# A change to a kernel

A Trainium2 kernel in raw Bass. Each change is traced through the code before it is run; then its result is given, and at the end why.

## The inputs

From the reference program:

~~~python
D_MODEL = 1024
BATCH = 1
SEQ = 256
DEPTH = 2
MLA_HEADS = 8
MLA_NOPE = 64
MLA_ROPE = 32
MLA_V = 64
MLA_Q_RANK = 768
MLA_KV_RANK = 256
DSA_HEADS = 4
DSA_DIM = 64
IDX_HEADS = 8
IDX_DIM = 32
DSA_TOPK_MAX = 256
RET_HEADS = 4
RET_DK = 64
RET_DV = 64
RET_CHUNK = 128
D_FF = 4 * D_MODEL
ROPE_THETA = 10000.0
EPS = 1e-6
Q_BLOCK = 128
MIX_WIDTH = MLA_HEADS * MLA_V + DSA_HEADS * DSA_DIM + RET_HEADS * RET_DV
MLA_COLS = (MLA_Q_RANK, MLA_KV_RANK, MLA_ROPE)
DSA_COLS = (DSA_HEADS * DSA_DIM, DSA_DIM, DSA_DIM, IDX_HEADS * IDX_DIM, IDX_DIM, IDX_HEADS)
RET_COLS = (RET_HEADS * RET_DK, RET_HEADS * RET_DK, RET_HEADS * RET_DV, RET_HEADS * RET_DV)
SPLITS = MLA_COLS + DSA_COLS + RET_COLS
IN_WIDTH = sum(SPLITS)
DEPTH_2 = 1
ATT_PATTERNS = ((128, 1), (512, 4), (2048, 16))
N_ATT_GROUPS = 3
HEADS_PER_GROUP = 4
ATT_HEADS = N_ATT_GROUPS * HEADS_PER_GROUP
HEAD_DIM = 64
ATT_WIDTH = ATT_HEADS * HEAD_DIM
ATT_OUT_WIDTH = HEADS_PER_GROUP * HEAD_DIM
RWKV_HEADS = 8
def setup_inputs(seed=0):
    out = dict(first_inputs(seed))
    for name, value in second_inputs(seed + 1).items():
        if name != "x":
            out[name + "_2"] = value
    return out
def setup_inputs(seed=0):
    import zlib
    import numpy as np
    out = dict(_drawn_inputs(seed))
    spreads = {}
    factors = {'q_norm_gain_2': 3.31,
     'k_norm_gain_2': 5.541,
     'rwkv_ln_b_2': 4.073,
     'b_group_router_2': 56.13,
     'b_expert_router_2': 3.072}
    for name, (base, spread) in spreads.items():
        noise = np.random.default_rng([zlib.crc32(name.encode()), seed]).standard_normal(out[name].shape)
        drawn = base * np.exp(spread * noise) if base else spread * noise
        out[name] = jnp.asarray(drawn.astype(out[name].dtype))
    for name, factor in factors.items():
        out[name] = (out[name] * factor).astype(out[name].dtype)
    return out
~~~

## The kernel

This version passes the check below. Parts that the changes do not touch are left out, as marked.

~~~python
from contextlib import ExitStack
import numpy as np
import concourse.bass as bass
import concourse.mybir as mybir
from concourse.alu_op_type import AluOpType as ALU
F32 = mybir.dt.float32
F32R = mybir.dt.float32r
ACT = mybir.ActivationFunctionType
AX = mybir.AxisListType
def col_blocks(width):
    return [(c, min(512, width - c)) for c in range(0, width, 512)]
P = 128
SEQ, D = 256, 1024
# ... lines 14 to 46 left out
NE = EG * EPG
# ... lines 48 to 52 left out
SLOT = 4096
SLOTS = 4
# ... lines 55 to 58 left out
IN_BLOCKS = col_blocks(C_CQ) + [(C_CQ + c, w) for c, w in col_blocks(IN_W - C_CQ)]
class Units:
    def __init__(self, full, read_act, read_dve, plan):
        self.full, self.read = full, {"A": read_act, "V": read_dve}
        self.u, last, cnt = {}, {}, {"A": 0, "V": 0}
        for stage, i, bank, eng in plan:
# ... lines 65 to 70 left out
class UnitView:
    def __init__(self, units, eng, psum, turn=None):
# ... lines 73 to 82 left out
    def begin(self, key):
        prev = self.U.u[key][4]
        for eng in "AV":
            self._wait_count(eng, max((c for e, c in prev if e == eng), default=0))
        return self.bank(key)
    def _wait_count(self, eng, idx):
        if idx > self.seen[eng]:
            self.seen[eng] = idx
            self.e.wait_ge(self.U.read[eng], self._at(self.U.cnt[eng], idx))
# ... lines 92 to 95 left out
    def wait_full(self, key):
        if self.U.u[key][0] > self.seen["full"]:
            self.seen["full"] = self.U.u[key][0]
            self.e.wait_ge(self.U.full, self.full_count(key))
        return self.bank(key)
    def emptied_by(self, key, ins, eng):
        n, bank, want, idx, _ = self.U.u[key]
        self.emptied[eng] += 1
        assert want == eng and idx == self.emptied[eng], (key, want, eng, idx, self.emptied)
        ins.then_inc(self.U.read[eng], 1)
# ... lines 106 to 112 left out
        self.full, self.read = full, {"A": read_act, "V": read_dve}
        self.u, cnt, last = {}, {"A": 0, "V": 0}, {}
        for key, bank, eng in plan:
# ... lines 116 to 119 left out
        for key, bank, eng in plan:
# ... lines 121 to 124 left out
class RoundView:
    def __init__(self, units, eng, psum, body):
        self.U, self.e, self.ps, self.body = units, eng, psum, body
    def bank(self, key):
        return self.ps[:, self.U.u[key][1], :]
    def full_at(self, key, ago=0):
        return (self.body + (1 - ago)) * self.U.n + self.U.u[key][0]
    def begin(self, key):
        eng, idx, ago = self.U.u[key][4]
        self.e.wait_ge(self.U.read[eng], (self.body + (1 - ago)) * self.U.cnt[eng] + idx)
        return self.bank(key)
    def finish(self, key, ins):
        ins.then_inc(self.U.full, 1)
    def wait_full(self, key, ago=0):
        self.e.wait_ge(self.U.full, self.full_at(key, ago))
        return self.bank(key)
    def emptied_by(self, key, ins):
        ins.then_inc(self.U.read[self.U.u[key][2]], 1)
    def wait_emptied(self, key, ago=0):
        _, _, eng, idx, _ = self.U.u[key]
        self.e.wait_ge(self.U.read[eng], (self.body + (1 - ago)) * self.U.cnt[eng] + idx)
# ... lines 146 to 211 left out
def layer_plan():
    proj = interleave("proj", len(IN_BLOCKS) * T, (4, 5, 6, 7), "A")
# ... lines 214 to 240 left out
def layer_pieces():
# ... lines 242 to 246 left out
    ff1 = lambda b: [(("ff1", b, j), "PV"[j], ("ff1", 2 * b + j)) for j in range(2)]
# ... lines 248 to 330 left out
    for name, _, _ in pieces:
# ... lines 332 to 340 left out
EPT = 2
MOE_SLOTS = 3 * EPT
SLOTS_E = 64
PASSES = SEQ // SLOTS_E
TURNS = NE // EPT
# ... lines 346 to 366 left out
    before, mid = (i[:, None] <= i[None, :]), (i < P // 2)[:, None]
# ... lines 368 to 409 left out
def program(nc, io, out):
    tables = shape_tables()
    with ExitStack() as ctx:
        def sb(name, words, rows=P):
            return ctx.enter_context(nc.sbuf_tensor(name, [rows, words], F32))
        def sem(name):
            return ctx.enter_context(nc.semaphore(name))
# ... lines 417 to 428 left out
        turns_i = ctx.enter_context(nc.sbuf_tensor("turns_i", [P, 1], mybir.dt.int32))
        with ExitStack() as first_block:
            def first_sb(name, shape, dtype=F32R):
                return first_block.enter_context(nc.sbuf_tensor(name, [P] + shape, dtype))
# ... lines 433 to 441 left out
        with ExitStack() as moe_rounded:
            moe_rounded.enter_context(nc.sbuf_tensor("under_y", [P, 22016], F32))
# ... lines 444 to 446 left out
        with ExitStack() as projections:
            def second_sb(name, shape, dtype=F32R):
                return projections.enter_context(nc.sbuf_tensor(name, [P] + shape, dtype))
# ... lines 450 to 456 left out
        psum = ctx.enter_context(nc.psum_tensor("psum", [P, 8, 512], F32))
        def shared(name):
            o, w = shared_at[name]
            return shared_c[:, o:o + w]
# ... lines 461 to 466 left out
        ident, causal = shared("ident"), shared("causal")
# ... lines 468 to 471 left out
        proj = area(0, T * IN_W).rearrange("p (t w) -> p t w", t=T)
# ... lines 473 to 530 left out
        oT = hTs[:, 1024:2048].rearrange("p (k s) -> p k s", k=4)
# ... lines 532 to 545 left out
        moe_slot = [ring[:, s * SLOT:(s + 1) * SLOT] for s in range(SLOTS)] + [area(j * SLOT, SLOT) for j in range(2)]
# ... lines 547 to 575 left out
        LW = SplitWeights(layer_pieces(), LU, raw_loaded, sem("weights_hi"), {"P": sem("weights_lo_pool"), "V": sem("weights_lo_dve")},
# ... lines 577 to 598 left out
        PW = SplitWeights(second_pieces(), SU, raw2_loaded, sem("weights2_hi"), {"P": sem("weights2_lo"), "V": None},
# ... lines 600 to 635 left out
        EU = RoundUnits(sem("moe_unit_full"), sem("moe_emptied_act"), sem("moe_emptied_dve"), moe_plan())
        moe_loaded = [sem(f"moe_loaded{s}") for s in range(MOE_SLOTS)]
# ... lines 638 to 640 left out
        places_ready = sem("places_ready")
# ... lines 642 to 646 left out
        def second_weight(name):
            kind, b = name
            if kind == "att_out":
                return io["w_att_out_2"][0].rearrange("(k p) n -> p k n", p=P), HPG * ATT_E // P, D
            if kind == "rwkv_out":
                return io["w_rwkv_out_2"][0].rearrange("(k p) n -> p k n", p=P), RW_W // P, D
            return io["w_out_2"][0, :, b * 512:b * 512 + 512].rearrange("(k p) n -> p k n", p=P), KD, 512
        def second_piece(name):
            (k, w), o = second_shape(name), second_at_w[name]
            return io["second_w"][:, o:o + k * w], k, w
        def second_slot(name):
            _, k, w = second_weight(name)
# ... lines 659 to 662 left out
        def layer_weight(name, l):
            (k, w), o = layer_shape(name), layer_at[name]
            return io["layer_w"][l, :, o:o + k * w], k, w
        def piece_words(W, j):
            _, k, w = layer_weight(W.pieces[j][0], 0) if W is LW else second_piece(W.pieces[j][0])
# ... lines 668 to 673 left out
        def row(name):
            o, w = ROWS[name]
            return io["rows2"][0:1, o:o + w].to_broadcast([P, w])
        @block.sync
        def _(sp):
            sp.dma_start(shared_c[:], io["shared_c"]).then_inc(consts_loaded, 16)
            sp.dma_start(x, io["x"][0].rearrange("(t p) d -> p t d", p=P)).then_inc(x_loaded, 16)
            sp.dma_start(phase_c[:, 0:first_w], io["first_c"]).then_inc(consts_loaded, 16)
            with sp.Fori(0, DEPTH) as l:
                for j, (name, _, _) in enumerate(LW.pieces):
# ... lines 684 to 686 left out
            units = UnitView(SU, sp, psum)
            for e in "PV":
                sp.wait_ge(LW.lo[e], (DEPTH + 1) * len(LW.lo_order[e]))
            for j, (name, _, _) in enumerate(PW.pieces):
# ... lines 691 to 693 left out
                if j == RAWS2 - 1:
# ... lines 695 to 697 left out
                    sp.dma_start(bias_tab[0:BUCKETS, :], io["rel_bias_table_2"]).then_inc(bias_tab_loaded, 16)
                    sp.dma_start(bias_tab[BUCKETS:BUCKETS + ATT_H, :], io["shared_c"][0:ATT_H, 0:ATT_H]).then_inc(bias_tab_loaded, 16)
                    for i, n in enumerate(("q_gain", "k_gain")):
                        sp.dma_start(qk_gain[:, i, :, :].rearrange("p g e -> p (g e)"), row(n)).then_inc(qk_gain_loaded, 16)
                    sp.dma_start(lora_w[0:LORA_W, 0, :], io["rwkv_w_up_2"][0]).then_inc(lora_loaded, 16)
                    sp.dma_start(lora_w[LORA_W:P, 0, :], io["rwkv_a_up_2"][0]).then_inc(lora_loaded, 16)
                    sp.dma_start(lora_w[:, 1, :], io["rwkv_g_up_2"][0, 0:P, :]).then_inc(lora_loaded, 16)
                    sp.dma_start(lora_w[0:LORA_G - P, 2, :], io["rwkv_g_up_2"][0, P:LORA_G, :]).then_inc(lora_loaded, 16)
# ... lines 706 to 718 left out
            sp.dma_start(bias_m, bass.AP(bias_dram.tensor, 0, [[1, P], [384, ATT_H], [1, SEQ]])).then_inc(bias_loaded, 16)
            units.wait_full(("gate", PROJ_GATE - 1))
            for name, _ in SW.blocks:
# ... lines 722 to 724 left out
            def matrices(first_expert):
                for i, w in enumerate(("w_expert_gate_2", "w_expert_up_2", "w_expert_down_2")):
                    for j in range(EPT):
                        yield moe_slot[EPT * i + j], io[w][first_expert + j], EPT * i + j
            for dst, src, s in matrices(0):
                units.wait_full(SW.last[s] if s < SLOTS else ("oT", 1))
                sp.dma_start(dst, src).then_inc(moe_loaded[s], 16)
            sp.wait_ge(places_ready, 1)
            def next_matrices(first_expert, read, half):
                for dst, src, s in matrices(first_expert):
                    if s % EPT == 0:
                        read.wait_full((("gate", half), ("up", half), ("y", half, 1))[s // EPT])
                    sp.dma_start(dst, src).then_inc(moe_loaded[s], 16)
            next_matrices(EPT, RoundView(EU, sp, psum, 0), 0)
            with sp.Fori(1, sp.value_load(turns_i[0:1, 0:1], min_val=TURNS // 2, max_val=TURNS // 2 * PASSES)) as body:
                next_matrices(body % (TURNS // 2) * (2 * EPT), RoundView(EU, sp, psum, body - 1), 1)
                next_matrices(body % (TURNS // 2) * (2 * EPT) + EPT, RoundView(EU, sp, psum, body), 0)
            sp.wait_ge(moe_done, 1)
            sp.dma_start(out[0].rearrange("(t p) d -> p t d", p=P), x).then_inc(out_stored, 16)
            sp.wait_ge(out_stored, 16)
        def bridge(pe, units, key, n):
            bank = units.begin(key)
            for _ in range(n):
                pe.matmul(bank[:, 0:SEQ], ident, shared("causal")[:, 0:SEQ], start=True, stop=True)
        def transposes(pe, units, stage, src):
            for j in range(4):
                bank = units.begin((stage, j))
                for kk in range(2):
                    for t in range(T):
                        k = 2 * j + kk
                        ins = pe.transpose(bank[:, kk * SEQ + t * P:kk * SEQ + (t + 1) * P],
                                           src[:, t, k * P:(k + 1) * P], ident)
                units.finish((stage, j), ins)
# ... lines 758 to 764 left out
        def _(pe):
            pe.wait_ge(consts_loaded, 32)
            def split_products(W, units, h, weight, turn):
# ... lines 768 to 771 left out
                def arrived(name):
                    j = W.index[name]
                    _, k, w = weight(name)
                    W.wait_lo(pe, j, turn)
                    return [W.part(j, which, k * w).rearrange("p (k n) -> p k n", k=k) for which in range(2)]
                def read(name, ins):
                    if W.pieces[W.index[name]][2] is None:
                        ins.then_inc(W.used, 1)
                def part(stage, name, cols, first_k, first, last, h=h):
# ... lines 781 to 790 left out
                    read(name, ins)
                return product, arrived, read, part
# ... lines 793 to 795 left out
            with pe.Fori(0, DEPTH) as l:
                units = UnitView(LU, pe, psum, l)
                product, arrived, read, part = split_products(LW, units, hTp, lambda name: layer_weight(name, l), l)
                def project_in(b, i):
                    part("proj", ("in", b, i), [(T * b, slice(0, IN_BLOCKS[b][1]))], 4 * i, i == 0, i == 1)
# ... lines 801 to 825 left out
                def turn_probs(g):
                    probs_ready.wait(pe, g + 1, l)
                    bank = units.begin(("PT", g))
                    for c in range(len(GROUPS[g][2]) * (GROUPS[g][1] + 1)):
                        ins = pe.transpose(bank[:, c * P:(c + 1) * P], scores[g % 2][:, c * P:(c + 1) * P], ident)
                    units.finish(("PT", g), ins)
                def attend_values(g):
# ... lines 833 to 835 left out
                    for j, h in enumerate(heads):
                        for s in range(t + 1):
                            c = j * (t + 1) + s
                            v = proj[:, s, C_AV:C_AV + DSA_E] if dsa else kv[:, s, h, NOPE:NOPE + MLA_V]
# ... lines 840 to 842 left out
                def turn_mix(j):
                    bank = units.begin(("mixT", j))
                    src = (mix_mla, mix_rest)[j // 2]
                    for kk in range(2):
                        for t in range(T):
                            k = 2 * (j % 2) + kk
                            ins = pe.transpose(bank[:, kk * SEQ + t * P:kk * SEQ + (t + 1) * P], src[:, t, k * P:(k + 1) * P], ident)
                    units.finish(("mixT", j), ins)
                def project_out(c, i, t, ks, last_of_piece=False):
                    w = arrived(("out", c, i))
                    key = ("wout", T * c + t)
                    bank = units.begin(key) if i == 1 and ks[0] == 0 else units.bank(key)
                    for k in ks:
                        ins = product(bank, [hTp[:, which, 4 * i + k, t * P:(t + 1) * P] for which in range(2)],
                                      [x_[:, k, :] for x_ in w], i == 1 and k == 0, i == 0 and k == 3)
                    if i == 0 and ks[-1] == 3:
                        units.finish(key, ins)
                    if last_of_piece:
                        read(("out", c, i), ins)
                bridge(pe, units, ("tr1", 0), 18)
                xn_ready.wait(pe, T, l)
                transposes(pe, units, "tr1", xn)
                bridge(pe, units, ("proj", 0), 9)
                units.wait_emptied(*(("tr1", j) for j in range(4)))
                for b in range(3):
                    project_in(b, 0)
                    project_in(b, 1)
                idx_roped.wait(pe, 1, l)
                for t in range(T):
                    bank = units.begin(("idxT", t))
                    for c in range(2):
                        pe.transpose(bank[:, c * P:(c + 1) * P], proj[:, t, C_QI + c * P:C_QI + (c + 1) * P], ident)
                    ins = pe.transpose(bank[:, 2 * P:3 * P], ki4[:, t, :, :].rearrange("p c e -> p (c e)"), ident)
# ... lines 876 to 878 left out
                for t in range(T):
                    bank = units.begin(("dsaT", t))
                    for c in range(2):
                        pe.transpose(bank[:, c * P:(c + 1) * P], proj[:, t, C_AQ + c * P:C_AQ + (c + 1) * P], ident)
                    pe.transpose(bank[:, 2 * P:3 * P], kd[:, t, :, :].rearrange("p c e -> p (c e)"), ident)
                    ins = pe.transpose(bank[0:QK, 3 * P:4 * P], proj[:, t, C_KR - NOPE:C_KR + ROPE], ident)
# ... lines 885 to 894 left out
                transposes(pe, units, "tr2", xn)
                project_in(5, 1)
                ret_roped.wait(pe, 1, l)
                for t in range(T):
                    bank = units.begin(("retT", t))
                    for c in range(4):
                        ins = pe.transpose(bank[:, c * P:(c + 1) * P], proj[:, t, C_RQ + c * P:C_RQ + (c + 1) * P], ident)
                    units.finish(("retT", t), ins)
                units.wait_emptied(*(("tr2", j) for j in range(4)))
# ... lines 904 to 918 left out
                units.wait_emptied(("proj", 5 * T), ("proj", 5 * T + 1))
                for t in range(T):
                    bank = units.begin(("retO", t))
                    for h in range(RET_H):
                        mine = [i for i, u in enumerate(RET_UNITS) if (u[0], u[2]) == (t, h % 2)]
                        for i in mine:
                            s = RET_UNITS[i][1]
                            ins = pe.matmul(bank[:, h * RET_E:(h + 1) * RET_E], ret_s[i][:, h // 2 * P:(h // 2 + 1) * P],
                                            proj[:, s, C_RV + h * RET_E:C_RV + (h + 1) * RET_E],
# ... lines 928 to 942 left out
                for j in range(4):
                    t, c0 = j // 2, 4 * (j % 2)
                    bank = units.begin(("mlaT", j))
                    for c in range(4):
                        ins = pe.transpose(bank[0:QK, c * P:(c + 1) * P], q[:, t, c0 + c, :], ident)
                    units.finish(("mlaT", j), ins)
                for j in range(4):
# ... lines 950 to 952 left out
                    for c in range(4):
                        ins = pe.transpose(bank[0:QK, c * P:(c + 1) * P], kv[:, t, c0 + c, 0:QK], ident)
# ... lines 955 to 959 left out
                for g in range(N_DSA, NG + 2):
# ... lines 961 to 965 left out
                    if n == 1:
                        units.wait_emptied(("mixT", 2), ("mixT", 3))
# ... lines 968 to 978 left out
                units.wait_emptied(*(("O", g) for g in range(NG)))
                turn_mix(1)
                units.wait_emptied(("mixT", 0))
                project_out(0, 0, 0, (0, 1))
                project_out(0, 0, 1, (0, 1))
                units.wait_emptied(("mixT", 1))
                project_out(0, 0, 0, (2, 3))
                project_out(0, 0, 1, (2, 3), True)
                for t in range(T):
                    project_out(1, 0, t, range(4), t == T - 1)
                bridge(pe, units, ("tr3", 0), 13)
                xn_ready.wait(pe, 3 * T, l)
                transposes(pe, units, "tr3", xn)
                bridge(pe, units, ("ff1", 0), 4)
                units.wait_emptied(*(("tr3", j) for j in range(4)))
                def ff1(b):
                    for j in range(2):
                        w = arrived(("ff1", b, j))
                        bank = units.begin(("ff1", 2 * b + j))
                        for f in range(2):
                            for k in range(KD):
                                ins = product(bank[:, f * SEQ:(f + 1) * SEQ], [part[:, k, f * P:(f + 1) * P] for part in w],
                                              [hTp[:, which, k, :] for which in range(2)], k == 0, k == KD - 1)
                        units.finish(("ff1", 2 * b + j), ins)
                def ff2(b):
                    hid_ready.wait(pe, 2 * b + 2, l)
                    for i in range(2):
# ... lines 1006 to 1015 left out
                        read(("ff2", b, i), ins)
                for b in range(FFB):
                    ff1(b)
# ... lines 1019 to 1021 left out
            units = UnitView(SU, pe, psum)
            def weights(name):
                s, i = SW.where[name]
                pe.wait_ge(slot_loaded[s], 16 * i)
                return second_slot(name)
            _, _, _, part2 = split_products(PW, units, hTp2, second_piece, 0)
            def project(stage, blocks):
                for b, (_, w) in enumerate(blocks):
                    for i in range(4):
                        part2(stage, (stage, b, i), [(T * b, slice(0, w))], 2 * i, i == 0, i == 3)
            bridge(pe, units, ("tr1", 0), 28)
            pe.wait_ge(xn2_ready, T)
            transposes(pe, units, "tr1", xn2)
            units.wait_emptied(*(("tr1", j) for j in range(4)))
            project("rw", RW_BLOCKS)
            pe.wait_ge(second_c_loaded, 16)
            pe.wait_ge(bias_tab_loaded, 32)
            bank, r = units.begin(("bias", 0)), slice(0, BUCKETS + ATT_H)
            units.finish(("bias", 0), pe.matmul(bank[0:ATT_H, 0:384], bias_tab[r, :], second("bucket_hot")[r, :],
                                                start=True, stop=True))
            project("qkv", QKV_BLOCKS)
            pe.wait_ge(lora_in, 1)
            for t in range(T):
                bank = units.begin(("loraT", t))
                pe.transpose(bank[:, 0:P], pf[:, t, C_XW:C_XG], ident)
                pe.transpose(bank[:, P:2 * P], pf[:, t, C_XG:C_XG + P], ident)
                units.finish(("loraT", t), pe.transpose(bank[0:LORA_G - P, 2 * P:3 * P], pf[:, t, C_XG + P:RW_IN], ident))
# ... lines 1049 to 1058 left out
            project("gate", GATE_BLOCKS)
            pe.wait_ge(bias_loaded, 16)
            pe.wait_ge(qk_ready, 1)
            for j in range(6):
                bank = units.begin(("qkT", j))
                for c in range(2):
                    for t in range(T):
                        col = j // 3 * ATT_W + (2 * (j % 3) + c) * P
                        ins = pe.transpose(bank[:, c * SEQ + t * P:c * SEQ + (t + 1) * P], qkv[:, t, col:col + P], ident)
                units.finish(("qkT", j), ins)
            units.wait_emptied(*(("qkT", j) for j in range(6)))
            for i in range(NA + 2):
                if i < NA:
# ... lines 1072 to 1074 left out
                    per_bank = 512 // SEQ if t else GRP
                    for g0 in range(0, GRP, per_bank):
                        g1 = min(g0 + per_bank, GRP)
                        pe.matmul(bank[:, g0 * nk:g1 * nk].rearrange("p (g k) -> p g k", k=nk), second("flip"),
                                  bias_m[:, g0 * HPG + hg:(g1 - 1) * HPG + hg + 1:HPG, SEQ - nk:SEQ], start=True, stop=False)
# ... lines 1080 to 1084 left out
                if 1 <= i <= NA:
# ... lines 1086 to 1088 left out
                    for c in range(GRP * (t + 1)):
                        ins = pe.transpose(bank[:, c * P:(c + 1) * P], att_s[(i - 1) % 2][:, c * P:(c + 1) * P], ident)
# ... lines 1091 to 1112 left out
            for t in range(T):
                pe.wait_ge(scaled, t + 1)
                for j, src in enumerate((bufA, bufB, bufK, bufR)):
                    bank = units.begin(("rwT", 4 * t + j))
                    for c in range(PAIRS):
                        ins = pe.transpose(bank[:, c * P:(c + 1) * P], src[:, t, c * P:(c + 1) * P], ident)
# ... lines 1119 to 1121 left out
            for k in range(2):
                for t in range(T):
                    ins = pe.transpose(bank[:, k * SEQ + t * P:k * SEQ + (t + 1) * P], att[:, t, k * P:(k + 1) * P], ident)
# ... lines 1125 to 1131 left out
            for t in range(T):
# ... lines 1133 to 1143 left out
                for i in range(len(LEVELS)):
                    for par in range(2):
# ... lines 1146 to 1148 left out
                        else:
                            units.wait_emptied(("TX", 8 * n + i - 1))
                            bank = units.begin(("TT", 8 * n + i))
                            for c in range(PAIRS):
                                ins = pe.transpose(bank[:, c * P:(c + 1) * P], m["T"][:, c, :], ident)
# ... lines 1154 to 1196 left out
                        if t:
                            ins = pe.matmul(o, rwT[3][r, c, tok], state[r, c, :], start=False, stop=True)
                    units.finish(("OUT", n), ins)
                if t == 0:
                    bank = units.begin(("state", 0))
                    for c in range(PAIRS):
                        o, cols = bank[:, c * P:(c + 1) * P], slice(c * P, (c + 1) * P)
                        pe.matmul(o, bufB[:, 0, cols], rw_u[:, 2 * c:2 * c + 2, :].rearrange("p h e -> p (h e)"), start=True, stop=False)
                        ins = pe.matmul(o, bufK[:, 0, cols], pf[:, 0, C_V + c * P:C_V + (c + 1) * P], start=False, stop=True)
                    units.finish(("state", 0), ins)
            bridge(pe, units, ("oT", 0), 18)
            pe.wait_ge(o_ready, 1)
            for j in range(2):
                bank = units.begin(("oT", j))
                for kk in range(2):
                    for t in range(T):
                        k = 2 * j + kk
                        ins = pe.transpose(bank[:, kk * SEQ + t * P:kk * SEQ + (t + 1) * P], bufA[:, t, k * P:(k + 1) * P], ident)
                units.finish(("oT", j), ins)
            w = weights(("rwkv_out", 0))
            units.wait_emptied(("oT", 0), ("oT", 1))
            for u in range(2 * T):
                t, c = u // 2, u % 2
                token_major(pe, units, ("yrw", u), lambda k: oT[:, k, t * P:(t + 1) * P], w[:, :, c * 512:(c + 1) * 512])
            bridge(pe, units, ("mixT", 0), 6)
            pe.wait_ge(mixed, 1)
            transposes(pe, units, "mixT", gates[:, :, 0:D])
            units.wait_emptied(*(("mixT", j) for j in range(4)))
            for c in range(2):
                w = weights(("out", c))
                for t in range(T):
                    token_major(pe, units, ("wout", T * c + t), lambda k: hT[:, k, t * P:(t + 1) * P], w)
            bridge(pe, units, ("tr2", 0), 10)
            pe.wait_ge(xn2_ready, 2 * T)
            transposes(pe, units, "tr2", xn2)
            units.wait_emptied(*(("tr2", j) for j in range(4)))
            pe.wait_ge(route_loaded, 48)
            for t in range(T):
                token_major(pe, units, ("route", t), lambda k: hT[:, k, t * P:(t + 1) * P], w_route)
            pe.wait_ge(fills_ready, 1)
            units.wait_emptied(*(("route", t) for t in range(T)))
            final = UnitView(FU, pe, psum)
            for u in range(2 * T):
# ... lines 1240 to 1248 left out
            half = lambda j: slice(j * SLOTS_E, (j + 1) * SLOTS_E)
            def gather(i, par):
                for kk in range(4):
                    k = 4 * i + kk
                    for t in range(T):
                        ins = pe.matmul(psum[:, 6 + i, kk * P:(kk + 1) * P], xn2[:, t, k * P:(k + 1) * P],
# ... lines 1255 to 1265 left out
            pe.sem_inc(EU.full, EU.n)
            pe.wait_ge(y_zero, 1)
            pe.wait_ge(places_ready, 1)
            bodies = pe.value_load(turns_i[0:1, 0:1], min_val=TURNS // 2, max_val=TURNS // 2 * PASSES)
            with pe.Fori(0, bodies) as body:
                units = RoundView(EU, pe, psum, body)
                def arrived(s, k, h):
                    pe.wait_ge(moe_loaded[s], body * 32 + (16 * h + 16))
                    return moe_slot[s].rearrange("p (k n) -> p k n", k=k)
                for h in range(2):
                    units.wait_emptied(("gx", 1 - h, 1), 1 - h)
                    for i, stage in enumerate(("gate", "up")):
                        w = [arrived(EPT * i + j, KD, h) for j in range(EPT)]
                        bank = units.begin((stage, h))
                        for k in range(KD):
                            for j in range(EPT):
                                ins = pe.matmul(bank[half(j), :], xe[h][:, k, half(j)], w[j][:, k, :], start=(k == 0), stop=(k == KD - 1))
                        units.finish((stage, h), ins)
                    pe.wait_ge(take_ready, body * 2 + (2 + h))
# ... lines 1285 to 1287 left out
                    units.wait_emptied(("up", h))
                    bank = units.begin(("hT", h))
                    for f in range(D_EXP // P):
                        ins = pe.transpose(bank[:, f * P:(f + 1) * P], hid[:, f * P:(f + 1) * P], ident)
# ... lines 1292 to 1296 left out
                    for i, a in enumerate((give[h], take[h])):
                        for t in range(T):
                            ins = pe.transpose(bank[:, i * SEQ + t * P:i * SEQ + (t + 1) * P], a[:, t, :, :].rearrange("p j n -> p (j n)"), ident)
                    units.finish(("gt", h), ins)
                    w = [arrived(2 * EPT + j, D_EXP // P, h) for j in range(EPT)]
                    units.wait_emptied(("hT", h))
                    for c in range(2):
                        bank = units.begin(("y", h, c))
                        for f in range(D_EXP // P):
                            for j in range(EPT):
                                ins = pe.matmul(bank[half(j), :], hidT[:, f, half(j)], w[j][:, f, c * 512:(c + 1) * 512],
                                                start=(f == 0), stop=(f == D_EXP // P - 1))
                        units.finish(("y", h, c), ins)
            units = RoundView(EU, pe, psum, bodies)
# ... lines 1311 to 1315 left out
        def sums_of_squares(act, parts, ready):
            for rows, scratch, c, _ in parts:
                act.activation(scratch, rows, ACT.Square, accum_out=sumsq[:, c:c + 1])
            act.drain()
            for _, _, c, width in parts:
                ins = act.activation(std[:, c:c + 1], sumsq[:, c:c + 1], ACT.Sqrt, bias=eps_c, scale=1.0 / width)
            ins.then_inc(ready, 1)
        def act_transposed(act, units, stage, gain):
            for j in range(0, 4, 2):
                bank = units.wait_full((stage, j))
                for kk in range(2):
                    k = 2 * j + kk
                    ins = act.activation(hT[:, k, :], bank[:, kk * SEQ:(kk + 1) * SEQ], ACT.Copy, scale=gain(k))
                units.emptied_by((stage, j), ins, "A")
        def dve_transposed(dve, units, stage, gain):
            for j in range(1, 4, 2):
                bank = units.wait_full((stage, j))
                for kk in range(2):
                    k = 2 * j + kk
                    ins = dve.tensor_scalar(hT[:, k, :], bank[:, kk * SEQ:(kk + 1) * SEQ], gain(k), None, ALU.mult)
                units.emptied_by((stage, j), ins, "V")
        def high_transposed(act, units, stage, gain, h, ready, js=range(4)):
            for j in js:
                bank = units.wait_full((stage, j))
                for kk in range(2):
                    k, g = 2 * j + kk, gain(2 * j + kk)
                    src = bank[:, kk * SEQ:(kk + 1) * SEQ]
                    ins = act.activation(h[:, 0, k, :], src, ACT.Copy, **({} if g is None else {"scale": g}))
                ins.then_inc(ready.sem, 1)
        def low_transposed(dve, units, stage, nth, gain, h, ready, turn, js=range(4), before=0):
            for i, j in enumerate(js):
                bank = units.wait_full((stage, j))
                ready.wait(dve, 4 * nth + before + i + 1, turn)
                for kk in range(2):
                    k, g = 2 * j + kk, gain(2 * j + kk)
                    src, hi, lo = bank[:, kk * SEQ:(kk + 1) * SEQ], h[:, 0, k, :].bitcast(F32), h[:, 1, k, :]
# ... lines 1352 to 1367 left out
        def _(act):
# ... lines 1369 to 1371 left out
            act.activation(eye_r[:], ident, ACT.Copy)
            act.activation(causal_r[:], causal, ACT.Copy).then_inc(rounded_set, 1)
            with act.Fori(0, DEPTH) as l:
                units = UnitView(LU, act, psum, l)
# ... lines 1376 to 1382 left out
                act.dma_start(gains[:], io["gains"][l]).then_inc(gains_loaded, 16)
# ... lines 1384 to 1386 left out
                high_transposed(act, units, "tr1", gain(G_MIX), hTp, hT_hi)
                def empty_proj(b):
                    c, w = IN_BLOCKS[b]
                    for t in range(T):
                        copy_out(("proj", T * b + t), proj[:, t, c:c + w], w)
# ... lines 1392 to 1429 left out
                units.wait_emptied(*(("proj", T * b + t) for t in range(T) for b in (2, 3)))
                sums_of_squares(act, [(proj[:, t, C_CQ:C_CKV], xn[:, t, 0:Q_RANK], t, Q_RANK) for t in range(T)] +
                                [(proj[:, t, C_CKV:C_RQ], xn[:, t, Q_RANK:D], T + t, KV_RANK) for t in range(T)], std_ready.sem)
# ... lines 1433 to 1438 left out
                for t in range(T):
                    bank = units.wait_full(("proj", 5 * T + t))
# ... lines 1441 to 1508 left out
            act.dma_start(gains[:, 0:2 * KD], io["gains2"]).then_inc(gains2_loaded, 16)
            act.dma_start(phase_c[:], io["second_c"]).then_inc(second_c_loaded, 16)
# ... lines 1511 to 1538 left out
            for b, (c, w) in enumerate(GATE_BLOCKS):
                while_projecting("gate", b, lambda: [empty(("gate", T * b + t), gates[:, t, c:c + w], w, ACT.Sigmoid) for t in range(T)])
# ... lines 1541 to 1597 left out
            for j in range(2):
                empty(("oT", j), oT[:, 2 * j:2 * j + 2, :].rearrange("p k s -> p (k s)"), 512)
            for j in range(4):
                empty(("mixT", j), hT[:, 2 * j:2 * j + 2, :].rearrange("p k s -> p (k s)"), 512)
            units.wait_emptied(("wout", 2 * T - 1))
            sums_of_squares(act, x_rows(), std2_ready)
            act_transposed(act, units, "tr2", gain2(KD))
# ... lines 1605 to 1613 left out
            act.wait_ge(places_ready, 1)
            act.sem_inc(EU.read["A"], EU.cnt["A"])
# ... lines 1616 to 1619 left out
            bodies = act.value_load(turns_i[0:1, 0:1], min_val=TURNS // 2, max_val=TURNS // 2 * PASSES)
            with act.Fori(0, bodies) as body:
                units = RoundView(EU, act, psum, body)
                for h in range(2):
                    bank = units.wait_full(("gate", h))
                    units.emptied_by(("gate", h), act.activation(silu_g, bank, ACT.Silu))
# ... lines 1626 to 1628 left out
                    act.activation(gate_rows, bank[:, 0:SEQ], ACT.Copy, accum_out=gate_slot)
                    act.drain()
                    units.emptied_by(("gt", h), act.activation(takeT[:], bank[:, SEQ:2 * SEQ], ACT.Copy))
# ... lines 1632 to 1649 left out
        def heads_of(c0, c1, e):
            return proj[:, :, c0:c1].rearrange("p t (h e) -> p t h e", e=e)
        @block.gpsimd
        def _(pool):
            pool.wait_ge(consts_loaded, 32)
            pool.sem_inc(LW.lo["P"], len(LW.lo_order["P"]))
            with pool.Fori(0, DEPTH) as l:
                units = UnitView(LU, pool, psum, l)
# ... lines 1658 to 1661 left out
                def wait_columns(c0, c1):
                    units.wait_emptied(*(("proj", T * b + t) for t in range(T)
# ... lines 1664 to 1668 left out
                for t in range(T):
                    ins = pool.tensor_copy(kd[:, t, :, :], proj[:, t, None, C_AK:C_KR].to_broadcast([P, 2, DSA_E]))
# ... lines 1671 to 1675 left out
            units = UnitView(SU, pool, psum)
# ... lines 1677 to 1682 left out
            pool.dma_start(w_route[:, :, 0:EG], io["w_group_router_2"][0].rearrange("(k p) n -> p k n", p=P)).then_inc(route_loaded, 16)
            pool.dma_start(w_route[:, :, EG:], io["w_expert_router_2"][0].rearrange("(k p) n -> p k n", p=P)).then_inc(route_loaded, 16)
# ... lines 1685 to 1691 left out
            eye = ident.unsqueeze(1).to_broadcast([P, PAIRS, P])
# ... lines 1693 to 1695 left out
                pool.tensor_tensor(m["TT"], m["NT"], second("level1T").unsqueeze(1).to_broadcast([P, PAIRS, P]), ALU.mult)
                pool.tensor_tensor(m["T"], m["T"], eye, ALU.add)
                pool.drain()
                pool.tensor_tensor(m["TT"], m["TT"], eye, ALU.add).then_inc(core_start, 1)
        def scale_rows(dve, parts):
            dve.reciprocal(rstd, std)
            dve.drain()
            for rows, scaled, c in parts:
                ins = dve.tensor_scalar(scaled, rows, rstd[:, c:c + 1], None, ALU.mult)
            return ins
        @block.vector
        def _(dve):
            dve.memset(stat[:], 1.0)
            dve.drain()
            dve.memset(eps_c, EPS).then_inc(consts_set, 1)
            dve.wait_ge(consts_loaded, 32)
            dve.wait_ge(x_loaded, 16)
            dve.sem_inc(x_done.sem, 1)
            dve.sem_inc(LW.lo["V"], len(LW.lo_order["V"]))
            with dve.Fori(0, DEPTH) as l:
                units = UnitView(LU, dve, psum, l)
# ... lines 1717 to 1721 left out
                def wait_columns(c0, c1):
                    units.wait_emptied(*(("proj", T * b + t) for t in range(T)
# ... lines 1724 to 1726 left out
                low_transposed(dve, units, "tr1", 0, gain(G_MIX), hTp, hT_hi, l)
                def index_scores(t):
                    nk = (t + 1) * P
                    s = score[:, 0:nk]
                    for i, (ti, heads) in enumerate(IDX_UNITS):
                        if ti != t:
                            continue
# ... lines 1734 to 1746 left out
                    dve.tensor_tensor(s, s, causal[:, T * P - nk:T * P], ALU.add)
                    dve.drain()
                def select_keys(t, rounds):
# ... lines 1750 to 1756 left out
                    if rounds[-1] == TOPK // 8 - 1:
                        dve.tensor_scalar(r, r, TAKEN, -MASKED, ALU.is_equal, ALU.mult)
                        dve.drain()
                        return dve.scalar_tensor_tensor(dsa_mask[:, t, 0:nk], r, MASKED, causal[:, T * P - nk:T * P], ALU.add, ALU.add)
# ... lines 1761 to 1788 left out
                dve.tensor_scalar(wi, proj[:, :, C_WI:C_CQ], IDX_H ** -0.5 * IDX_E ** -0.5, None, ALU.mult)
                for t in range(T):
                    ins = dve.tensor_copy(ki4[:, t, :, :], proj[:, t, None, C_KI:C_WI].to_broadcast([P, 4, IDX_E]))
# ... lines 1792 to 1804 left out
                scale_rows(dve, [(proj[:, t, C_CQ:C_CKV], xn[:, t, 0:Q_RANK], t) for t in range(T)] +
                           [(proj[:, t, C_CKV:C_RQ], xn[:, t, Q_RANK:D], T + t) for t in range(T)]
# ... lines 1807 to 1810 left out
                low_transposed(dve, units, "tr2", 1, gain(G_QKV), hTq, hT_hi, l)
# ... lines 1812 to 1844 left out
                units.wait_emptied(("proj", 5 * T), ("proj", 5 * T + 1))
                dve.tensor_tensor(mix_rest[:, :, 512 - RET_H * RET_E:512],
                                  ret_o.rearrange("p (t h) e -> p t (h e)", t=T), proj[:, :, C_RG:IN_W],
# ... lines 1848 to 1858 left out
                low_transposed(dve, units, "mixT", 2, mix_gain, hTp, hT_hi, l, (2, 3))
# ... lines 1860 to 1866 left out
                low_transposed(dve, units, "mixT", 2, mix_gain, hTp, hT_hi, l, (0, 1), 2)
# ... lines 1868 to 1879 left out
                for b in range(FFB + 1):
                    for j in range(2 if b < FFB else 0):
                        i = 2 * b + j
                        bank = units.wait_full(("ff1", i))
                        units.emptied_by(("ff1", i), dve.tensor_scalar(hid_sq[i % 4], bank, 0.0, None, ALU.max), "V")
# ... lines 1885 to 2210 left out
            dve.sem_inc(places_ready, 1)
            dve.wait_ge(places_ready, 1)
# ... lines 2213 to 2231 left out
            dve.sem_inc(EU.read["V"], EU.cnt["V"])
            bodies = dve.value_load(turns_i[0:1, 0:1], min_val=TURNS // 2, max_val=TURNS // 2 * PASSES)
            with dve.Fori(0, bodies) as body:
                units = RoundView(EU, dve, psum, body)
                for h in range(2):
                    units.wait_full(("gt", 1 - h), 1 - h)
                    take_rows(body * 2 + (1 + h), 1 - h).then_inc(take_ready, 1)
                    bank = units.wait_full(("up", h))
                    units.wait_emptied(("gate", h))
                    units.emptied_by(("up", h), dve.tensor_tensor(hid, bank, silu_g, mul))
# ... lines 2242 to 2245 left out
                    for c in range(2):
                        bank = units.wait_full(("y", h, c))
                        dve.wait_ge(y_high, body * 4 + (2 * h + c + 1))
# ... lines 2249 to 2260 left out
def kernel(**inputs):
# ... lines 2262 to 2283 left out
    io = {n: nc.dram_tensor(f"in_{n}", a.shape, F32, kind="ExternalInput").ap() for n, a in arrays.items()}
# ... lines 2285 to 2291 left out
~~~

## The check

Each version is built for the chip and then run in the instruction-level simulator with its race detector on. The run must end, and the outputs must be finite and agree with the reference within bounds. A version can fail by a data race, a semaphore race, a deadlock, NaN or inf, wrong values, a read of memory that it has not written, or a refusal by the build. The simulator fills memory that was never written with NaN and refuses most reads of bytes that still belong to an earlier tile. The race detector takes semaphore waits and drains, with what follows from them, as order. Queue order serves between TensorE's matmuls and transposes, except in the row-tile case below; on another engine it does not order a compute instruction's write after an earlier compute instruction's read, whatever the distance. It also counts as data races, when nothing orders them, two engines on one PSUM bank and 32-partition quadrant, reads included; two matmuls from different row tiles of one tiling mode into one bank and quadrant; and two Pool instructions in which different Q7 cores both read or both write the same 16 partitions, the cores being counted from each operand's start partition. A wait on an engine's compute instruction covers its earlier compute instructions. Most reads of SBUF or PSUM bytes last written under another tensor's name are refused, padding included.

## Change 1, to the kernel above

~~~diff
--- before.py
+++ after.py
@@ -732,8 +732,10 @@
             sp.wait_ge(places_ready, 1)
             def next_matrices(first_expert, read, half):
                 for dst, src, s in matrices(first_expert):
+                    if s // EPT == 1:
+                        continue
                     if s % EPT == 0:
-                        read.wait_full((("gate", half), ("up", half), ("y", half, 1))[s // EPT])
+                        read.wait_full((("gate", half), None, ("y", half, 1))[s // EPT])
                     sp.dma_start(dst, src).then_inc(moe_loaded[s], 16)
             next_matrices(EPT, RoundView(EU, sp, psum, 0), 0)
             with sp.Fori(1, sp.value_load(turns_i[0:1, 0:1], min_val=TURNS // 2, max_val=TURNS // 2 * PASSES)) as body:
@@ -1703,6 +1705,15 @@
             for rows, scaled, c in parts:
                 ins = dve.tensor_scalar(scaled, rows, rstd[:, c:c + 1], None, ALU.mult)
             return ins
+            pool.wait_ge(places_ready, 1)
+            def next_up(first_expert, read, half):
+                read.wait_full(("up", half))
+                for j in range(EPT):
+                    pool.dma_start(moe_slot[EPT + j], io["w_expert_up_2"][first_expert + j]).then_inc(moe_loaded[EPT + j], 16)
+            next_up(EPT, RoundView(EU, pool, psum, 0), 0)
+            with pool.Fori(1, pool.value_load(turns_i[0:1, 0:1], min_val=TURNS // 2, max_val=TURNS // 2 * PASSES)) as body:
+                next_up(body % (TURNS // 2) * (2 * EPT), RoundView(EU, pool, psum, body - 1), 1)
+                next_up(body % (TURNS // 2) * (2 * EPT) + EPT, RoundView(EU, pool, psum, body), 0)
         @block.vector
         def _(dve):
             dve.memset(stat[:], 1.0)
~~~

### Trace

1. The hunks in the diff's order.
   - Hunk 1, in `next_matrices` on the sync engine: `if s // EPT == 1: continue` skips slots 2 and 3, and the middle entry of the wait tuple becomes `None`. It touches `moe_slot[2]`, `moe_slot[3]`, `moe_loaded[2]` and `moe_loaded[3]`.
   - Hunk 2, nine added lines after `return ins` in front of `@block.vector`: `pool.wait_ge(places_ready, 1)`, a helper `next_up`, one call and one `pool.Fori` with two calls. They name `moe_slot[EPT + j]`, `moe_loaded[EPT + j]`, `w_expert_up_2` and the round units' `("up", half)`.

2. Slot numbers. `matrices(first_expert)` yields for i = 0, 1, 2 (gate, up, down) and j = 0, 1 the index `EPT * i + j`. With `EPT = 2` this gives gate = 0, 1, up = 2, 3, down = 4, 5. `s // EPT == 1` holds for exactly 2 and 3, so the skip hits both up matrices and nothing else. Could `read.wait_full(None)` be evaluated and fail in `self.U.u[None]`? The wait sits behind `s % EPT == 0`, so s is 0, 2 or 4, and 2 leaves by the `continue`. The indices used are 0 and 2, and `None` is never picked.

3. Do the remaining sync loads keep their guards? Slots 0 and 1 are written after `wait_full(("gate", half))`, slots 4 and 5 after `wait_full(("y", half, 1))`. The dropped wait on `("up", half)` guarded slots 2 and 3. For slots 4 and 5 the wait on the last `y` unit of the half covers all four down products, since a wait on a TensorE instruction covers its earlier ones, and `y` is issued after `up`. No new exposure on slots 0, 1, 4 and 5.

4. The first load is unchanged: `for dst, src, s in matrices(0)` is a separate loop that does not go through `next_matrices`. It still issues all six DMAs, each with `.then_inc(moe_loaded[s], 16)`. After it every `moe_loaded[s]` reaches 16, slots 2 and 3 included.

5. Which function holds the added Pool lines? The lines around them are:
   - `def scale_rows(dve, parts):` at eight spaces,
   - its body at twelve, `dve.reciprocal(rstd, std)` down to `return ins`,
   - then `pool.wait_ge(places_ready, 1)` at twelve spaces,
   - then `@block.vector` at eight.
   
   The Pool program's last printed lines, `pool.drain()` and `pool.tensor_tensor(m["TT"], m["TT"], eye, ALU.add).then_inc(core_start, 1)`, stand before `def scale_rows`. So the added lines are in the body of `scale_rows`, behind its unconditional `return ins`. The hunk header `-1703,6 +1705,15` agrees: three context lines, nine added, three context lines, nothing between.

6. Does Python object to them? `pool` is not a parameter of `scale_rows`, but a name in unreachable code is never looked up. `next_up` and `body` only become locals of `scale_rows`. `ins`, `dve`, `rows`, `scaled` and `c` keep their meaning, so `scale_rows(dve, ...)` returns the same instruction as before. The function compiles, and not one of the added instructions is emitted. Thus there is no Pool DMA, no Pool `value_load` and no Pool loop in the built kernel.

7. Increments of `moe_loaded[2]` and `moe_loaded[3]` in the built kernel. The printed lines that increment `moe_loaded` are the initial loop (16 each) and `next_matrices`, which now skips these two. Both semaphores therefore stop at 16. Could an omitted line add more? In the original program `next_matrices` supplied the later 16s in a count that the waits use exactly, so an additional omitted increment would have disturbed that count.

8. The readers. TensorE runs `pe.wait_ge(moe_loaded[s], body * 32 + (16 * h + 16))` inside `arrived(s, k, h)`. For `stage` "up" (i = 1) the list `w = [arrived(EPT * i + j, KD, h) for j in range(EPT)]` waits on slots 2 and 3.
   - body 0, h = 0: needs 16, has 16, passes. The `gate` and `up` products run.
   - body 0, h = 0, down: slots 4 and 5 need 16, have 16, pass.
   - body 0, h = 1, gate: slots 0 and 1 need 32. The sync call `next_matrices(EPT, RoundView(EU, sp, psum, 0), 0)` waits for `("gate", 0)` of body 0 and adds 16, giving 32. Passes.
   - body 0, h = 1, up: slots 2 and 3 need 32, have 16 for ever. TensorE stops here.
   - A middle or last body, for example body 1: would need 48 and 64, and is never reached.

9. Could the body loop run zero times or avoid h = 1? `bodies` is loaded with `min_val=TURNS // 2`, and `for h in range(2)` is unrolled inside the body, so the first body always contains h = 1. The stall does not depend on routing data or on timing.

10. What the others do then. TensorE never finishes `("up", 1)`. Vector waits at `units.wait_full(("up", h))` with h = 1. Scalar can empty `("gate", 1)` and then lacks `("gt", 1)`. Sync, in body 1, passes `("gate", 1)`, loads slots 0 and 1, and waits on `("y", 1, 1)`, which needs TensorE. None of them can raise `moe_loaded[2]`, so no path releases TensorE.

11. Is there a race or stale read before that point? The skipped DMAs only remove writes to slots 2 and 3, and the up product of h = 0 reads the initial experts' data, correct for the first turn. The later experts' stale data is never multiplied, because the wait blocks first, so wrong values cannot come out. The earlier phases are untouched, since `scale_rows` emits the same instructions. Nothing printed is left for the build to refuse.

12. Weighing: the only fault found is certain on every schedule. The up loads were taken from the sync queue and their replacement lies behind a `return`, so `moe_loaded[2]` stays at 16 while TensorE requires 32 in body 0, h = 1. The forecast is a run that never ends.

Verdict before the run: it deadlocks (chance of passing: 2 in 100).

### Result

The version deadlocked.

~~~text
DeadlockException: Deadlock detected!
simulate(): machine quiescent with 6 timeline(s) still parked — deadlock:
  The program has branches, so an instruction said to be still to come may never run.
  Core 0: PE is stuck at I-5063 (EventSemaphore, just before kernel.py:1284): moe_loaded2 (Sem203) is 16 and must be >= 32. Everything found on this core that adds to it has run; SP I-627 (DMACopy, kernel.py:731) is the last in program order.
  Core 0: SP is stuck at I-677 (DMACopy, kernel.py:739): moe_unit_full (Sem198) is 25 and must be >= 32. PE I-4933 (Matmult, kernel.py:1284) adds 1 on each pass of its loop, and PE is stuck in that loop at I-5063; 15 more instructions would add to it.
  Core 0: PL is stuck at I-8430 (EventSemaphore, just after kernel.py:1701): barrier_Pool_Activation_PE_DVE_SP_gather (Sem96) is 0 and must be >= 4. ACT I-8421 (Drain) would add 1, but comes 12 instructions after I-6504, where ACT is stuck; 3 more instructions would add to it.
  Core 0: DVE is stuck at I-8375 (RegisterAlu, just before kernel.py:2252): moe_unit_full (Sem198) is 25 and must be >= 26. PE I-4933 (Matmult, kernel.py:1284) adds 1 on each pass of its loop, and PE is stuck in that loop at I-5063; 15 more instructions would add to it.
  Core 0: ACT is stuck at I-6504 (Activation, kernel.py:1629): moe_unit_full (Sem198) is 25 and must be >= 29. PE I-4933 (Matmult, kernel.py:1284) adds 1 on each pass of its loop, and PE is stuck in that loop at I-5063; 15 more instructions would add to it.
~~~

## Trying a fix

Steps 5 and 8 found it: moe_loaded2 (Sem203) is 16 where PE needs 32. PL stands just after kernel.py:1701, the core_start line that closes its program, with no added load behind it. The loads need that place, outside `scale_rows`.

~~~diff
--- before.py
+++ after.py
@@ -1700,10 +1700,4 @@
                 pool.drain()
                 pool.tensor_tensor(m["TT"], m["TT"], eye, ALU.add).then_inc(core_start, 1)
-        def scale_rows(dve, parts):
-            dve.reciprocal(rstd, std)
-            dve.drain()
-            for rows, scaled, c in parts:
-                ins = dve.tensor_scalar(scaled, rows, rstd[:, c:c + 1], None, ALU.mult)
-            return ins
             pool.wait_ge(places_ready, 1)
             def next_up(first_expert, read, half):
@@ -1715,4 +1709,10 @@
                 next_up(body % (TURNS // 2) * (2 * EPT), RoundView(EU, pool, psum, body - 1), 1)
                 next_up(body % (TURNS // 2) * (2 * EPT) + EPT, RoundView(EU, pool, psum, body), 0)
+        def scale_rows(dve, parts):
+            dve.reciprocal(rstd, std)
+            dve.drain()
+            for rows, scaled, c in parts:
+                ins = dve.tensor_scalar(scaled, rows, rstd[:, c:c + 1], None, ALU.mult)
+            return ins
         @block.vector
         def _(dve):
~~~

Pool now emits every later up load after `("up", half)` is full, so `moe_loaded[2]` and `moe_loaded[3]` reach 32 for h = 1 and 32 more per body. Each write and increment follows TensorE's wait and reads. The remaining risk is that these semaphores now take increments from the sync queue and then the Pool queue, and that Pool computes a run-time expert address. A pass is likely. Chance of passing: 84 in 100.

The patched version stopped with an error in the simulator.

~~~text
RuntimeError: Attempt to update semaphore #203 moe_loaded2 in software dma but it must start at 0 and instead its value is 16
~~~

### A second try, on top of the first

The first try cured its fault: Pool's loads are now issued, and a second fault that the deadlock hid shows. The message says that semaphore #203, moe_loaded2, is 16 where a software DMA needs 0 at its start. The 16 comes from the sync loop over `matrices(0)`, which loads slot 2 and adds 16; Pool's first `next_up(EPT, ...)` then uses the same semaphore through its software queue. The change moved only the later up loads. `moe_loaded[3]` has the same history. A repair can give each of the two semaphores one kind of DMA from its first increment. Letting Pool issue the first up loads too does that and keeps every count TensorE waits for. The wait on `SW.last[s]` has to go with them; sync keeps its own as well, since slots 4 and 5 may rest on it.

~~~diff
--- before.py
+++ after.py
@@ -729,5 +729,6 @@
             for dst, src, s in matrices(0):
                 units.wait_full(SW.last[s] if s < SLOTS else ("oT", 1))
-                sp.dma_start(dst, src).then_inc(moe_loaded[s], 16)
+                if s // EPT != 1:
+                    sp.dma_start(dst, src).then_inc(moe_loaded[s], 16)
             sp.wait_ge(places_ready, 1)
             def next_matrices(first_expert, read, half):
@@ -1700,4 +1701,7 @@
                 pool.drain()
                 pool.tensor_tensor(m["TT"], m["TT"], eye, ALU.add).then_inc(core_start, 1)
+            for s in range(EPT, 2 * EPT):
+                units.wait_full(SW.last[s])
+                pool.dma_start(moe_slot[s], io["w_expert_up_2"][s - EPT]).then_inc(moe_loaded[s], 16)
             pool.wait_ge(places_ready, 1)
             def next_up(first_expert, read, half):
~~~

Pool's first DMA finds both semaphores at 0, and the totals stay 16, 32 and so on. Slots 2 and 3 are overwritten only after TensorE's last products from them, as before. The risks are that Pool's `units` likely still is the `SU` view at that point, that a left-out sync wait may have guarded the slots, and that the run-time address in Pool's loop has not been simulated. None looks probable. Chance of passing: 80 in 100.

The patched version passed the check.

The pass bears out both parts: Pool's up loads run inside its own program, and `moe_loaded[2]` and `moe_loaded[3]` take increments from Pool alone. The patched version, not run on a chip, cures both faults and keeps the move of the later up loads, extending it to the first ones. Sync's retained waits for slots 2 and 3 rest on a guess about slots 4 and 5, which no run tested alone; that `units` is the `SU` view rested on left-out lines. The second fault was hidden by the `return`, not by the deadlock as the second try says: while no added Pool load was emitted, it could not arise.

## Why change 1 failed

The rule that decides the deadlock comes from the code: a wait needs increments that are really issued. Before the change `next_matrices` supplied 16 for each up slot for every turn after the first, behind `("up", half)`. On a chip (not run) the same wait could never be met; the Trainium skill's page on debugging hangs lists unsatisfiable semaphore waits as a cause.

The first try uncovered a second fault, which the `return` had hidden. The Trainium skill's page on DMA asks for a dedicated semaphore that is 0 at its first DMA use, and the simulator applies this to the first software DMA. Sync's hardware DMAs had already raised the two up semaphores. Before the change sync issued all loads that count on them, so no queue took over a semaphore in use. Moving the later part of a counted stream to Pool therefore needs a semaphore that is 0 at Pool's first DMA on it, for example with the earlier part on Pool too or a fresh semaphore for Pool's part.

The trace in hindsight. Steps 5 and 8 decided the first result, and the run confirms both. Step 7 argued from the exact counts that no left-out line adds to `moe_loaded[2]`; that was an inference, and the message settles it.

One detail of step 10 is false: the unit that it names for Scalar. TensorE issues `("gt", 1)` before the two `y` units, and `("y", 1, 1)` is 32, so `("gt", 1)` is 30. Scalar stops at 29, one unit earlier, in the left-out lines between the `Silu` and the `gate_rows` copy; that unit is likely `("hT", 1)`. The verdict does not depend on it. The last sentence of step 6 is also false as written: the built kernel has other Pool DMAs, such as those into `w_route`, and the loop `pool.Fori(0, DEPTH)`. Of the Pool DMAs and loops, only the added ones are missing.

The trace asked whether the Pool lines run, but not whether they would work once they did. Step 4 left the first loads with sync and noted that slots 2 and 3 reach 16; that value is what the first Pool DMA then met.

To carry over. When a change moves DMAs from one engine's queue to another, check that the new lines are really executed in that engine's program, not behind a `return` in a helper, and recount each completion semaphore against the first wait that needs more than the initial load. If the new queue is Pool's, check also that each semaphore is still 0 at Pool's first DMA on it: move the initial load too, or give Pool its own semaphore.
